# A change to a kernel

A Trainium2 kernel in raw Bass. Each change is traced through the code before it is run; then its result is given, and at the end why.

## The inputs

From the reference program:

~~~python
D_MODEL = 1024
BATCH = 1
SEQ = 256
DEPTH = 1
LRU_WIDTH = 512
LRU_BLOCKS = 8
LRU_BLOCK_DIM = LRU_WIDTH // LRU_BLOCKS
LRU_C = 8.0
CONV_WIDTH = 4
GDN_HEADS = 4
GDN_DK = 128
GDN_DV = 128
GDN_CHUNK = 64
SB_HEADS = 8
SB_DH = 64
SB_BLOCK = 128
GLA_HEADS = 4
GLA_DK = 128
GLA_DV = 128
GLA_GATE_RANK = 16
GLA_TAU = 16.0
GLA_CHUNK = 16
N_BRANCHES = 4
BRANCH_WIDTH = 512
N_EXPERTS = 16
N_GROUPS = 4
EXPERTS_PER_GROUP = N_EXPERTS // N_GROUPS
TOP_K = 2
D_EXPERT = 512
LN_EPS = 1e-5
NORM_EPS = 1e-6
DN_ALPHA = (2 * DEPTH) ** 0.25
DN_BETA = (8 * DEPTH) ** -0.25
IN_SPLITS = (
    LRU_WIDTH,
    3 * GDN_HEADS * GDN_DK,
    GDN_HEADS,
    GDN_HEADS,
    GDN_HEADS * GDN_DV,
    3 * SB_HEADS * SB_DH,
    GLA_HEADS * (2 * GLA_DK + GLA_DV),
    GLA_GATE_RANK,
    GLA_HEADS * GLA_DV,
    N_BRANCHES * D_MODEL,
)
D_IN = sum(IN_SPLITS)
_first_inputs = first_inputs
_narrow_inputs = first_inputs
DEPTH_2 = 2
N_MIXERS = 2
N_LAYERS_A = (DEPTH_2 + 1) // 2
def setup_inputs(seed=0):
    out = dict(first_inputs(seed))
    for name, value in second_inputs(seed + 1).items():
        if name != "x":
            out[name + "_2"] = value
    return out
def setup_inputs(seed=0):
    import zlib
    import numpy as np
    out = dict(_drawn_inputs(seed))
    spreads = {}
    factors = {'ada_b_2': 6.74,
     'pre_norm_2': 7.525,
     'post_norm_2': 8.0,
     'diff_lambda_2': 8.0,
     'diff_subln_2': 8.0}
    for name, (base, spread) in spreads.items():
        noise = np.random.default_rng([zlib.crc32(name.encode()), seed]).standard_normal(out[name].shape)
        drawn = base * np.exp(spread * noise) if base else spread * noise
        out[name] = __import__('jax').numpy.asarray(drawn.astype(out[name].dtype))
    for name, factor in factors.items():
        out[name] = (out[name] * factor).astype(out[name].dtype)
    return out
~~~

## The kernel

This version passes the check below. Parts that the changes do not touch are left out, as marked.

~~~python
import math
from collections import Counter
from contextlib import ExitStack
import numpy as np
import concourse.bass as bass
from concourse import mybir
F32 = mybir.dt.float32
I32 = mybir.dt.int32
F32R = mybir.dt.float32r
ALU = mybir.AluOpType
ACT = mybir.ActivationFunctionType
AX = mybir.AxisListType
S = 256
D = 1024
DT = D // 128
LRU, BRANCH, HEADS = 512, 512, 4
EXPERTS, D_EXPERT = 16, 512
GROUPS, IN_GROUP = 4, 4
# ... lines 19 to 22 left out
A_IN, DIFF_IN = 1736, 3072
# ... lines 24 to 28 left out
R = 6
UNIT = 2048
# ... lines 31 to 47 left out
BRANCH_ORDER = [0, 2, 3, 1]
PROJ_UNITS = {"a": 2, "b": 8, "c": 6, "d": 8}
STEPS = [("proj", w, u) for w in "abcd" for u in range(PROJ_UNITS[w])]
def _put(after, steps):
    k = STEPS.index(after) + 1
    STEPS[k:k] = steps
PROJ = list(STEPS)
WHOLE = 2
# ... lines 56 to 60 left out
_put(PROJ[6], [("b_conv", 1), ("b_conv", 2)])
_put(PROJ[7], [("b_conv", 3), ("b_conv", 4)])
_put(PROJ[8], [("b_conv", 5), ("b_conv", 6), ("b_silu", 0)])
_put(PROJ[9], [("b_conv", 7), ("a_gates",)])
_put(PROJ[10], [("b_conv", 8), ("b_silu", 1)])
_put(PROJ[11], [("a_mult", 0)])
_put(PROJ[12], [("a_mult", 1)])
_put(PROJ[13], [("b_conv", 9), ("b_conv", 10)])
_put(PROJ[14], [("a_scan",)])
_put(PROJ[15], [("b_conv", 11)])
_put(PROJ[16], [("b_silu", 2)])
_put(PROJ[18], [("b_norm",)])
for p in range(WHOLE, len(PROJ)):
    _put(("cols",) if p == 3 else PROJ[p - 2], [("split", p)])
for n in reversed(range(EARLY_ADA)):
    _put([s for s in STEPS if s[0] == "proj"][2 + n * 16 // EARLY_ADA], [("ada", n)])
def _weave(steps, tiles):
    out, put = [], 0
    for n, s in enumerate(steps):
# ... lines 80 to 84 left out
_MERGE = [("merge", k) for k in range(4 * DT)]
_put(("split", 23), [("c_z", 0)])
STEPS.append(_MERGE[0])
for hp in range(4):
    if hp < 3:
        STEPS.append(("c_z", hp + 1))
    STEPS += [("c_cum", hp)] + _MERGE[2 * hp + 1:min(2 * hp + 3, 8)] + [("c_out", hp)]
STEPS += [("d_gate",), ("b_pre",)] + [("ada", n, 1) for n in range(NEXT_ADA)]
STEPS += [_MERGE[8], _MERGE[9], ("d_attn",), _MERGE[10], ("d_intra",)]
STEPS += _weave([("d_chunk", c) for c in range(16)], _MERGE[11:14])
STEPS += [("d_end",), _MERGE[14], _MERGE[15], ("b_rows",), ("b_decay",), _MERGE[16], _MERGE[17], ("b_kk",), _MERGE[18],
          ("b_nat",), _MERGE[19]]
# ... lines 97 to 103 stand in the diff
        return w[k % 8 * 128:k % 8 * 128 + 128, k // 8 * 2048:k // 8 * 2048 + 2048].rearrange("(t p) n -> p t n", p=128), 1, 2048
    return w[(k - 32) * 256:(k - 32) * 256 + 256, 8192:9216].rearrange("(t p) n -> p t n", p=128), 2, 1024
def expert_units():
    out = []
    for s in range(RUNS + 1):
# ... lines 109 to 113 left out
def weight_loads(A):
    out = []
    def cols(w, c0, n):
# ... lines 117 to 123 left out
        out.append((w[r0:r0 + n, :].rearrange("(t p) n -> p t n", p=p), m, w.shape[1], p))
    def square(w):
        for r in range(0, D, 256):
            rows(w, r, 256)
    w_in, w_branch = A["w_in"][0], A["w_branch"][0]
# ... lines 129 to 135 stand in the diff
    for step, *which in STEPS:
        if step == "proj":
# ... lines 138 to 154 stand in the diff
            if half:
                mix = "dsa" if layer == 0 else "diff"
                marks["attention", layer] = len(out)
                cols(A[mix + "_w_in_2"][0], 0, A_IN if layer == 0 else DIFF_IN)
                if layer == 0:
                    for n in range(NEXT_ADA, ADA_UNITS):
                        ada(1, n)
                square(A[mix + "_w_out_2"][0])
            marks[layer, half] = len(out)
            g, u, d = (A["ffn_w_%s_2" % k][layer][half] for k in ("gate", "up", "down"))
            for c in range(0, D_FF, 256):
                c = min(c, D_FF - 256)
                cols(g, c, 256)
                cols(u, c, 256)
                rows(d, c, 256)
    return out, marks
class Line:
    def __init__(self, eng, sem, own):
        self.eng, self.sem, self.own = eng, sem, own
# ... lines 174 to 179 left out
    def tell(self, ins, name, n=1):
        self.sent[name] += n
        ins.then_inc(self.sem(name), n)
    def see(self, name, k=1):
        self.seen[name] += k
        self.eng.wait_ge(self.sem(name), self.seen[name])
# ... lines 186 to 188 left out
def build(nc, A, out):
    ctx = ExitStack()
    sems = {}
    def sem(name):
        if name not in sems:
            sems[name] = ctx.enter_context(nc.semaphore("s_" + name))
        return sems[name]
    def buf(name, *shape, dt=F32, ctx=ctx):
        return ctx.enter_context(nc.sbuf_tensor(name, list(shape), dt))
    loads, marks = weight_loads(A)
    moe = marks["moe"]
    split_no = {}
    expert_at = {u: moe + k for k, u in enumerate(expert_units())}
# ... lines 202 to 208 stand in the diff
        split_no[first + 3], split_no[first + 4], split_no[first + 2] = k + 2, k + 3, k + 4
    lo_at = {n: 2 * (k + 1) for n, k in split_no.items()}
    def lo_wait(eng, n, r=0, back=0):
        eng.wait_ge(sem("w_lo"), r * 12 + (lo_at[n] - back))
    def is_wide(n):
        return any(a <= n < a + k and (n - a) % 3 < 2 for a, k in split_runs)
# ... lines 215 to 219 left out
    def quad_ends(layer, k):
        return sum(len(QUAD_UNITS[QUADS[l][j]]) for l, j in DRAINS[:DRAINS.index((layer, k)) + 1])
    with ctx:
        merged = buf("merged", 128, DT, S)
        m0 = ExitStack()
        w_lo = buf("w_lo", 128, R, UNIT, dt=F32R, ctx=m0)
        m0.close()
        ring = buf("ring", 128, R, UNIT)
        m0 = ExitStack()
        xm_hi = buf("xm_hi", 128, DT, S, dt=F32R, ctx=m0)
        buf("xT_place", 128, DT, S, ctx=m0)
        wm_hi = buf("wm_hi", 128, 2, UNIT, dt=F32R, ctx=m0)
        m0.close()
        xs = buf("xs", 128, 2, D)
        m0 = ExitStack()
        rows_lo = buf("rows_lo", 128, 2, DT, 128, dt=F32R, ctx=m0)
        rows_hi = buf("rows_hi", 128, 2, DT, 128, dt=F32R, ctx=m0)
        m0.close()
        xT = buf("xT", 128, DT, S)
        rowbc = buf("rowbc", 128, 4, D)
# ... lines 240 to 243 left out
        wr = buf("wr", 128, DT, 16)
        router_bias = buf("router_bias", 128, 16)
        ada_row = buf("ada_row", 128, 512)
        cols = buf("cols", 128, 128)
# ... lines 248 to 252 left out
        P = ctx.enter_context(nc.psum_tensor("P", [128, 8, 512], F32))
        m0 = ExitStack()
# ... lines 255 to 261 left out
        parity = buf("parity", 128, 2, ctx=m0)
        small = buf("small", 128, 128, ctx=m0)
        wsm = buf("wsm", 128, DT, 24, ctx=m0)
        lrT = buf("lrT", 16, S, ctx=m0)
        wup = buf("wup", 16, 512, ctx=m0)
# ... lines 267 to 272 stand in the diff
        m1 = ExitStack()
        sb_q = buf("sb_q", 128, 4, S, ctx=m1)
        sb_k = buf("sb_k", 128, 4, S, ctx=m1)
        sb_v = buf("sb_v", 128, 2, 512, ctx=m1)
        gl_q = buf("gl_q", 128, 4, S, ctx=m1)
        gl_k = buf("gl_k", 128, 4, S, ctx=m1)
        m2 = ExitStack()
        wsm_parts = buf("wsm_parts", 128, 2, DT, 40, dt=F32R, ctx=m2)
        m2.close()
        gl_v = buf("gl_v", 128, 2, 512, ctx=m1)
        m2 = ExitStack()
# ... lines 284 to 289 left out
        xm_lo = buf("xm_lo", 128, DT, S, dt=F32R, ctx=m2)
        a_i, a_t, nsq = yT[1], yT[3], merged
        m2.close()
        m2 = ExitStack()
        c_zs = buf("c_zs", 128, 2, 2, 384, ctx=m2)
        c_e = buf("c_e", 128, 2, 2, 384, ctx=m2)
        c_sp = buf("c_sp", 128, 2, 2, 384, ctx=m2)
        c_w = buf("c_w", 128, 2, 2, 384, ctx=m2)
        m2.close()
        m2 = ExitStack()
# ... lines 300 to 326 stand in the diff
        m0 = ExitStack()
        hid = buf("hid", 128, 2, S, ctx=m0)
        hid_hi = buf("hid_hi", 128, 4, S, dt=F32R, ctx=m0)
        hid_lo = buf("hid_lo", 128, 4, S, dt=F32R, ctx=m0)
        x_parts = buf("x_parts", 128, 2, DT, S, dt=F32R, ctx=m0)
# ... lines 332 to 335 left out
        m1 = ExitStack()
        w_hi = buf("w_hi", 128, R, UNIT, dt=F32R, ctx=m1)
        rt = buf("rt", 128, 16, 32, ctx=m1)
        sc = buf("sc", 128, 32, ctx=m1)
        comb = buf("comb", 128, 32, ctx=m1)
        iota_i = buf("iota_i", 128, SLOTS, dt=I32, ctx=m1)
        slot_no = buf("slot_no", 128, SLOTS, ctx=m1)
        own_no = buf("own_no", 128, TILES, ctx=m1)
        srt = buf("srt", 128, 64, ctx=m1)
        tile_group = buf("tile_group", 128, 8, dt=I32, ctx=m1)
        to_slot = buf("to_slot", 128, 2, SLOTS, dt=F32R, ctx=m1)
        to_token = buf("to_token", 128, TILES, S, dt=F32R, ctx=m1)
        slot_diag = buf("slot_diag", 128, 2, 128, ctx=m1)
        own_w = buf("own_w", 128, 2, IN_GROUP, ctx=m1)
        run_w = buf("run_w", 128, RUNS, ctx=m1)
        y_hi = buf("y_hi", 128, D, dt=F32R, ctx=m1)
        y_lo = buf("y_lo", 128, D, dt=F32R, ctx=m1)
        m1.close()
        m1 = ExitStack()
        m2 = ExitStack()
# ... lines 356 to 364 left out
        m2 = ExitStack()
        buf("w_hi_again", 128, R, UNIT, ctx=m2)
        proj = buf("proj", 128, 2, DIFF_IN, ctx=m2)
# ... lines 368 to 400 left out
        def _(sp):
            for i in range(2):
                sp.dma_start(xs[:, i, :], A["x"][0][i * 128:i * 128 + 128, :]).then_inc(sem("x_rest" if i else "x_here"), 16)
# ... lines 404 to 418 left out
            for n, load in enumerate(loads):
                if n >= R:
                    sp.wait_ge(sem(after_unit[n - R][0]), after_unit[n - R][1])
# ... lines 422 to 424 left out
                if moe <= n < moe + len(expert_at):
                    sp.dma_start(ring[:, n % R, :], expert_source(*load)).then_inc(sem("unit%d" % (n % R)), 16)
                    continue
                src, m, k, p = load
                sp.dma_start(ring[0:p, n % R, 0:m * k].rearrange("p (m k) -> p m k", k=k), src)\
                  .then_inc(sem("unit%d" % (n % R)), 16)
            for i in range(2):
                sp.wait_ge(sem("x_final"), i + 1)
                sp.dma_start(out[0][i * 128:i * 128 + 128, :], xs[:, i, :]).then_inc(sem("stored"), 16)
            sp.wait_ge(sem("stored"), 32)
        @block.gpsimd
        def _(pool):
# ... lines 437 to 440 left out
            def load(dst, src, name, **kw):
                pool.dma_start(dst, src, **kw).then_inc(sem(name), 16)
# ... lines 443 to 507 left out
            def store_quad(layer, k):
                rows, p = raw_rows(layer, QUADS[layer][k])
                pool.wait_ge(sem("ada_out"), DRAINS.index((layer, k)) + 1)
                pool.dma_start(rows, ada_row[0:p:32, :]).then_inc(sem("ada_stored"), 16)
            def load_modr(layer):
                pool.wait_ge(sem("ada_stored"), 16 * (1 + DRAINS.index((layer, ADA_QUADS - 1))))
                load(modr[:, layer, :], mod_raw[layer].rearrange("(p q) -> p q", q=128), "modr_here")
            def store_mod(layer):
                g.see("modr")
                pool.dma_start(mod[layer].rearrange("(p q) -> p q", q=128), modr[:, layer, :]).then_inc(sem("mod_stored"), 16)
                pool.wait_ge(sem("mod_stored"), 16 * (layer + 1))
# ... lines 519 to 529 stand in the diff
            g.done(pool.iota(iota_i[:, 0:TILES], [[128, TILES]], 0, channel_multiplier=1))
            g.done(pool.tensor_copy(own_no[:, :], iota_i[:, 0:TILES]))
            g.mark("masks")
            for k in range(EARLY, ADA_QUADS):
                store_quad(0, k)
            load_modr(0)
            load(adab[:, :, :], A["ada_b_2"].rearrange("l (p q) -> p l q", q=128), "modr_here")
            store_mod(0)
            def mod_row(layer, k):
                return mod[layer][k * D:k * D + D]
            def load_pre(n):
# ... lines 541 to 545 left out
                load(pre_scale, mod_row(layer, 3 * sub + 1).partition_broadcast(128), "pre_here")
                load(pre_rows[:, 1, :], A["pre_norm_2"][layer][sub].partition_broadcast(128), "pre_here")
                g.see("pre_scaled")
                load(pre_shift, mod_row(layer, 3 * sub).partition_broadcast(1), "shift_here")
            load_pre(0)
            for n in range(6):
                layer, sub = n // 3, n % 3
                g.see("post_free")
                load(rowbc[:, 0, :], A["post_norm_2"][layer][sub].partition_broadcast(128), "post_here")
                load(rowbc[:, 1, :], mod_row(layer, 3 * sub + 2).partition_broadcast(128), "post_here")
# ... lines 556 to 564 left out
        def _(pe):
            t = Line(pe, sem, "pe")
            unit = [0]
            def take(ahead=0):
                n = unit[0]
                unit[0] += 1
                pe.wait_ge(sem("unit%d" % (n % R)), 16 * (n // R + 1))
                return ring[:, n % R, :]
            def mm(o, l, r, start=True, stop=True, **kw):
                return pe.matmul(o, l, r, start=start, stop=stop, **kw)
            def mm3(o, l, r, start, stop):
                mm(o, l[0], r[0], start, False)
                mm(o, l[0], r[1], False, False)
                return mm(o, l[1], r[0], False, stop)
            def turn_tile(i, ready=None, src=xs, bank=2):
                if ready:
                    t.see(ready)
                for b in range(2):
                    for k in range(4):
                        o = P[:, bank + 2 * b + i, k * 128:k * 128 + 128]
                        x = pe.transpose(o, src[:, i, (4 * b + k) * 128:(4 * b + k + 1) * 128], ident[:, :])
                    t.tell(x, "xt_psum%d" % b)
            def turn_normed(n, i):
# ... lines 588 to 596 left out
                t.see("turnable")
                for b in range(2):
                    for k in range(4):
                        c = (4 * b + k) * 128
                        x = mm(P[:, turn_bank(n) + 2 * i + b, k * 128:k * 128 + 128], h[:, i, c:c + 128], ident[:, :], start=False,
                               skip_group_check=True)
                    t.tell(x, "xt_psum%d" % b)
# ... lines 604 to 625 stand in the diff
                for k in range(2):
                    x = part(2, last[0], k, 1)
                t.tell(x, "unit_used")
                part(3, last[1], 0, 1)
                turn_first()
                t.tell(part(3, last[1], 1, 1), name)
            def proj_bank():
                k = t.sent["proj"]
                if k >= 2:
                    pe.wait_ge(sem("proj_out"), k - 1)
                return k % 2
            def whole_unit():
                w = take().rearrange("p (m n) -> p m n", n=256)
                for c in range(2):
                    bank = proj_bank()
                    for d in range(DT):
                        x = mm(P[:, bank, 0:S], w[:, d, c * 128:c * 128 + 128], xT[:, d, :], start=d == 0, stop=d == DT - 1)
                    t.tell(x, "proj")
            def split_unit(p, rows):
                n = unit[0]
                unit[0] += 1
                lo_wait(pe, n)
                w = [part.rearrange("p (m n) -> p m n", n=256) for part in (wm_hi[:, p % 2, :], w_lo[:, n % R, :])]
                for k in range(2):
                    bank, r = proj_bank(), slice(k * 128, k * 128 + 128)
                    for d in range(DT):
                        if rows:
                            x = mm3(P[:, bank, 0:256], (xm_hi[:, d, r], xm_lo[:, d, r]), [part[:, d, :] for part in w],
                                    start=d == 0, stop=d == DT - 1)
                        else:
                            x = mm3(P[:, bank, 0:S], [part[:, d, r] for part in w], (xm_hi[:, d, :], xm_lo[:, d, :]),
                                    start=d == 0, stop=d == DT - 1)
                    t.tell(x, "proj")
# ... lines 659 to 695 left out
            def p_c_z(hp):
                if hp == 0:
                    t.see("a_done")
                    pe.wait_ge(sem("b_rs"), 1)
                    pe.wait_ge(sem("proj_out"), 2 * sum(PROJ_UNITS[w] for w in "abc"))
# ... lines 701 to 729 left out
            def p_d_attn():
                t.see("d_q")
                pe.wait_ge(sem("y2"), 4)
                pe.wait_ge(sem("ada_out"), DRAINS.index((1, 0)) + 1)
# ... lines 734 to 810 left out
            def p_b_xy(lv, half):
# ... lines 812 to 814 left out
                for u in range(4 * half, 4 * half + 4):
                    o = slice((u % 4) * 128, (u % 4) * 128 + 128)
# ... lines 817 to 820 left out
            def p_b_uw():
                t.see("b_dve")
                for u in range(8):
                    o = slice((u % 4) * 128, (u % 4) * 128 + 128)
                    mm(P[:, 2 + u // 4, o], b_XT[:, u, :], b_vb[:, u, :])
                    x = mm(P[:, 4 + u // 4, o], b_kbg[:, u, :], b_XT[:, u, :])
                t.tell(x, "b_uw")
# ... lines 828 to 836 left out
            def p_b_o(c):
                i, b = c // 2, 64 * (c % 2)
                r = slice(b, b + 64)
# ... lines 840 to 844 left out
                for hh in range(4):
                    u = 4 * i + hh
                    o = P[:, 6 + hh // 2, (hh % 2) * S + c * 64:(hh % 2) * S + c * 64 + 64]
                    if c:
                        mm(o, b_S[:, (c - 1) % 2, hh, :], b_qd[:, u, r], stop=False)
                    x = mm(o, b_vn[r, hh, :], b_at[r, u, r], start=not c)
                t.tell(x, "b_o")
# ... lines 852 to 869 stand in the diff
                for c in range(4):
                    x = mm(P[:, k % 2, S:2 * S], held["w"][:, c, (d % 4) * 128:(d % 4) * 128 + 128], yT[n][:, c, :],
                           start=c == 0, stop=c == 3)
                t.tell(x, "branch_psum")
            def p_ada(n, layer=0):
                unit_no = ADA_ORDER[layer][n]
                q = min(unit_no // 8, 4)
                k = QUADS[layer].index(q)
                d = unit_no % 8 if q < 4 else 2 * (unit_no - 32)
                w = take().rearrange("p (m n) -> p m n", n=2048 if q < 4 else 1024)
                if n == 0 and layer == 0:
                    t.see("cond")
                if d == 0:
                    earlier = [m for m, (l, j) in enumerate(DRAINS[:DRAINS.index((layer, k))]) if BANKS[l][j] == BANKS[layer][k]]
                    if earlier:
                        pe.wait_ge(sem("ada_out"), earlier[-1] + 1)
                for dd in range(w.shape[1]):
                    for j in range(w.shape[2] // 512):
                        x = mm(P[32 * j:32 * j + 1, BANKS[layer][k], :], cols[:, V_C + d + dd:V_C + d + dd + 1],
# ... lines 889 to 891 left out
            def fill_ada(count):
                for _ in range(count):
                    p_ada(late_ada[0])
                    late_ada[0] += 1
            pe_steps = {"cols": p_cols, "small": p_small, "beta": p_beta, "proj": p_proj, "a_gates": p_a_gates, "b_norm": p_b_norm,
                        "c_z": p_c_z, "c_cum": p_c_cum, "c_out": p_c_out, "d_gate": p_d_gate, "d_attn": p_d_attn,
                        "d_intra": p_d_intra, "d_chunk": p_d_chunk, "d_end": p_d_end, "b_rows": p_b_rows,
                        "b_kk": p_b_kk, "b_nat": p_b_nat, "b_y": p_b_y, "b_xy": p_b_xy, "b_uw": p_b_uw, "b_w": p_b_w,
                        "b_o": p_b_o, "b_end": p_b_end, "merge": p_merge, "ada": p_ada}
            def first_mixer():
                for i in range(2):
                    pe.wait_ge(sem("x_rest" if i else "x_here"), 16)
                    turn_tile(i, bank=4)
                x_taken()
# ... lines 906 to 914 stand in the diff
                for d in range(DT):
                    if arriving and d % 4 == 0:
                        t.see("x_hi" if d else "x_hi0")
                    mm(o, x_hi[:, d, r], w[0][:, d, :], start=d == 0, stop=False)
                    mm(o, x_hi[:, d, r], w[1][:, d, :], start=False, stop=False)
                for d in range(DT):
                    if arriving and d % 4 == 0:
                        t.see("x_lo")
                    x = mm(o, x_lo[:, d, r], w[0][:, d, :], start=False, stop=d == DT - 1)
                return x
            def gate_up(f, w, gate, up, col, read):
                if read is not None:
                    pe.wait_ge(sem("hid"), read)
                for k, src in enumerate((gate, up)):
                    for d in range(DT):
                        x = mm3(P[0:w, f % 2, k * S:k * S + S], [part[:, d, col:col + w] for part in src],
                                (x_hi[:, d, :], x_lo[:, d, :]), start=d == 0, stop=d == DT - 1)
                return x
            def down(f, w, wd, row, ready, start, stop, tiles=(0, 1)):
                pe.wait_ge(sem("hid"), ready)
                for i in tiles:
                    for c in range(2):
                        x = mm3(P[:, 4 + 2 * i + c, :], [part[0:w, f, i * 128:i * 128 + 128] for part in (hid_hi, hid_lo)],
                                [part[0:w, row, c * 512:c * 512 + 512] for part in wd], start=start, stop=stop)
                return x
            def unit_at(n0, j, r, wide=256):
                lo_wait(pe, n0 + j, r)
                return [w[:, (n0 + j) % R, 0:(DT * wide if wide != D else UNIT)].rearrange("p (m n) -> p m n", n=wide)
                        for w in (w_hi, w_lo)]
            def first_tiles(n, n0, h0):
                wide = unit_at(n0, 0, 0), unit_at(n0, 1, 0)
# ... lines 946 to 954 left out
                wide = unit_at(n0, 3, 0), unit_at(n0, 4, 0)
                pe.wait_ge(sem("hid_rows"), rows + 1)
                gate_up(2, 128, wide[0], wide[1], 0, None).then_inc(sem("gu"), 1)
# ... lines 958 to 962 left out
                gate_up(3, 128, wide[0], wide[1], 128, None).then_inc(sem("gu"), 1)
# ... lines 964 to 967 left out
            def four_tiles(n0, r, h0):
                wide = [None, None]
                for f in range(4):
                    c = f // 2
                    if f % 2 == 0:
                        wide = unit_at(n0, 3 * c, r), unit_at(n0, 3 * c + 1, r)
                    gate_up(f, 128, wide[0], wide[1], (f % 2) * 128, r * 4 + (h0 + f - 1)).then_inc(sem("gu"), 1)
# ... lines 975 to 1014 left out
            def expert_unit(name, s, half):
                n = expert_at[name, s, half]
                lo_wait(pe, n)
# ... lines 1018 to 1035 left out
            def down_half(s, half):
                w = expert_unit("w_down", s, half)
                r = slice(s % 2 * 128, s % 2 * 128 + 128)
                first, last = s % IN_GROUP == 0, s % IN_GROUP == IN_GROUP - 1
# ... lines 1040 to 1050 left out
            def experts():
                turn_tile(1, "turnable")
# ... lines 1053 to 1059 left out
                for s in range(RUNS + 1):
# ... lines 1061 to 1067 left out
                    if s < RUNS:
# ... lines 1069 to 1072 left out
                        else:
                            pe.wait_ge(sem("ada_out"), DRAINS.index((0, EARLY + s)) + 1)
# ... lines 1075 to 1114 left out
            def ffn(n):
# ... lines 1116 to 1120 left out
                wide = unit_at(m, 0, 0), unit_at(m, 1, 0)
                gate_up(0, 128, wide[0], wide[1], 0, k0 - 1).then_inc(sem("gu"), 1)
                gate_up(1, 128, wide[0], wide[1], 128, k0).then_inc(sem("gu"), 1)
                held, last = unit_at(m - R, 5, 0, D), unit_at(m, 2, 0, D)
# ... lines 1125 to 1132 left out
            def turns(pieces):
                for k in range(0, len(pieces), 4):
# ... lines 1135 to 1137 left out
                    part = pieces[k:k + 4]
# ... lines 1139 to 1141 left out
            def project(sub, widths):
                for n, (u, i) in enumerate(project_order(len(widths))):
                    w, width = unit_at(unit[0] + u, 0, 0), widths[u]
                    k = t.sent["proj"]
                    pe.wait_ge(sem("proj_out"), k - 1)
                    t.tell(one_tile(P[:, k % 2, 0:width], i, [p[:, :, 256 - width:256] for p in w], arriving=u == 0), "proj")
# ... lines 1148 to 1223 left out
            def differential(sub):
# ... lines 1225 to 1231 left out
                def scores(n):
# ... lines 1233 to 1236 left out
                    else:
                        pe.wait_ge(sem("proj_out"), t.sent["proj"])
# ... lines 1239 to 1275 left out
                def ahead(u):
# ... lines 1277 to 1288 left out
        def _(act):
            a = Line(act, sem, "act")
            def f(o, i, fn, name=None, **kw):
                a.done(act.activation(o, i, fn, **kw), name)
# ... lines 1293 to 1295 left out
            def take_xT(sub=None):
                a.see("xt_psum1", 2)
                bank = 4 if sub else 6
# ... lines 1299 to 1309 left out
            def high(n0, js, r=0):
                for j in js:
                    if n0 + j in split_no:
                        slot, half = (n0 + j) % R, UNIT // 2
                        act.wait_ge(sem("unit%d" % slot), r * 16 + 16 * ((n0 + j) // R + 1))
                        for c in (0, half):
                            act.activation(w_hi[:, slot, c:c + half], ring[:, slot, c:c + half],
                                           ACT.Copy).then_inc(sem("w_hi"), 1)
# ... lines 1318 to 1325 left out
            def a_angles():
                a.see("sp_in")
                f(rope[:, :, :, :], rope[:, :, :, :], ACT.Sin)
            def a_cols():
# ... lines 1330 to 1360 left out
            def high_proj(p):
                n = marks["proj"][p]
                act.wait_ge(sem("unit%d" % (n % R)), 16 * (n // R + 1))
                for c in (0, UNIT // 2):
                    act.activation(wm_hi[:, p % 2, c:c + UNIT // 2], ring[:, n % R, c:c + UNIT // 2], ACT.Copy).then_inc(sem("w_hi"), 1)
# ... lines 1366 to 1391 left out
            def a_a_mult(half):
# ... lines 1393 to 1397 left out
            def a_a_scan():
# ... lines 1399 to 1445 left out
            def a_b_nat():
                a.see("b_nat")
                f(b_X[:, :, :], P[:, 6:8, :], ACT.Copy, "branch_act")
            def a_b_y(lv, half):
                a.see("b_Yp")
                f(b_Y[:, 4 * half:4 * half + 4, :], P[:, 2 + half, :].rearrange("p (h s) -> p h s", s=128), ACT.Copy, "b_Y")
            def a_b_uw():
                a.see("b_uw")
                f(b_u[:, :, :], P[:, 2:4, :], ACT.Copy)
                f(b_wT[:, :, :], P[:, 4:6, :], ACT.Copy, "branch_act")
            def a_b_end():
                a.see("b_o", 4)
                f(b_sq[:, :, :], P[:, 6:8, :], ACT.Square, "squares")
                a.see("square_sums")
                rsqrt(b_sq[:, :, :], P[:, 2:4, :], 1 / 128, eps_ln[:, 1:2], "branch_act")
            def a_merge(k):
                if k >= 2:
# ... lines 1463 to 1469 stand in the diff
                         "b_end": a_b_end, "merge": a_merge, "ada": a_ada}
            def table(fn):
                f(st[:, 63:64], eps_ln[:, 0:1], fn)
            def layer_norm_rs(eps=0):
# ... lines 1474 to 1488 left out
            tiles, unit = [0], [moe]
            def high_at(n):
                act.wait_ge(sem("unit%d" % (n % R)), 16 * (n // R + 1))
                for c in (0, UNIT // 2):
                    act.activation(w_hi[:, n % R, c:c + UNIT // 2], ring[:, n % R, c:c + UNIT // 2], ACT.Copy).then_inc(sem("w_hi"), 1)
            def sorted_rows(k, q, bank):
                a.see("x_sorted")
                r = slice(k % 2 * 128, k % 2 * 128 + 128)
                f(x_parts[:, :, 2 * q:2 * q + 2, r], P[:, bank, :].rearrange("p (h c s) -> p h c s", h=2, s=128), ACT.Copy, "x_taken")
            def y_high(k):
# ... lines 1499 to 1501 left out
                for c in range(2):
                    f(y_hi[:, c * 512:c * 512 + 512], P[:, 5 + c, :], ACT.Copy, "run_hi")
# ... lines 1504 to 1668 left out
            def a_differential(n):
# ... lines 1670 to 1675 left out
                def head_roots(hg, fn):
                    o = sq_o[:, hg * 512:hg * 512 + 512]
                    if fn == ACT.Ln:
                        a.see("square_sums")
                        bank = (0, 1, 2 + (a.sent["pt_out"] + 1) % 2, 4)[hg]
# ... lines 1681 to 1717 left out
        def _(dve):
            v = Line(dve, sem, "dve")
            def tt(o, x, y, op, name=None):
                v.done(dve.tensor_tensor(o, x, y, op), name)
# ... lines 1722 to 1734 left out
            def take_xT(sub=None):
                v.see("xt_psum0", 2)
                bank = 2 if sub else 4
# ... lines 1738 to 1753 left out
            def low(n0, js, r=0):
                for j in js:
                    n = n0 + j
                    if n in split_no:
                        slot, half = n % R, UNIT // 2
                        for q, c in enumerate((0, half)):
                            dve.wait_ge(sem("w_hi"), r * 12 + (2 * split_no[n] + q + 1))
                            dve.tensor_tensor(w_lo[:, slot, c:c + half], ring[:, slot, c:c + half],
                                              w_hi[:, slot, c:c + half].bitcast(F32), ALU.subtract).then_inc(sem("w_lo"), 1)
            def rope_angles():
# ... lines 1764 to 1787 left out
            def v_cols():
# ... lines 1789 to 1791 left out
                hi, lo = (wsm_parts[:, h, :, 0:32].rearrange("p d (e n) -> p d e n", e=2) for h in range(2))
# ... lines 1793 to 1824 left out
            def low_proj(p):
                n = marks["proj"][p]
                for q, c in enumerate((0, UNIT // 2)):
                    dve.wait_ge(sem("w_hi"), 2 * split_no[n] + q + 1)
                    dve.tensor_tensor(w_lo[:, n % R, c:c + UNIT // 2], ring[:, n % R, c:c + UNIT // 2],
                                      wm_hi[:, p % 2, c:c + UNIT // 2].bitcast(F32), ALU.subtract).then_inc(sem("w_lo"), 1)
            def v_a_conv(half):
                dve.wait_ge(sem("proj_out"), 4)
# ... lines 1833 to 1841 left out
            def v_a_mult(half):
# ... lines 1843 to 1848 left out
            def v_a_scan():
# ... lines 1850 to 1857 left out
            def v_b_conv(c):
                dve.wait_ge(sem("proj_out"), 5 + c)
# ... lines 1860 to 1978 left out
            def v_b_w(c):
                i, b = c // 2, 64 * (c % 2)
                r = slice(b, b + 64)
# ... lines 1982 to 1985 left out
                tt(b_vn[r, :, :], b_u[r, 4 * i:4 * i + 4, :], P[r, 2, :].rearrange("p (h s) -> p h s", s=128), ALU.subtract, "b_dve")
            def v_b_o(c):
# ... lines 1988 to 1996 left out
                if c < 2:
                    if c:
                        dve.wait_ge(sem("b_o"), c + 1)
                    tt(b_S[:, (c + 1) % 2, :, :], new, along(small[:, 92 + 4 * c:96 + 4 * c], 128), ALU.mult)
            def v_b_end():
                v.see("branch_act")
                branch_end(b_sq[:, :, :].rearrange("p a b -> p (a b)"), 6, V_NB, gate_b, yT[1], "y1")
                v.mark("b_read")
            def v_merge(k):
                d = k % DT
                v.see("sg")
                if d % 4 == 3:
                    v.mark("unit_used", 3)
                p = P[:, k % 2, S:2 * S]
                if k < DT:
                    stt(merged[:, d, :], sg[:, k % 2, :], 1.0, p, ALU.add, ALU.mult, "merged")
# ... lines 2013 to 2019 stand in the diff
                         "b_kk": v_b_kk, "b_nat": v_b_nat, "b_y": v_b_y, "b_xy": v_b_xy, "b_uw": v_b_uw,
                         "b_w": v_b_w, "b_o": v_b_o, "b_end": v_b_end, "merge": v_merge}
            def layer_affine(i, g, b, name=None):
                tt(xs[:, i, :], xs[:, i, :], rowbc[:, g, :], ALU.mult)
                tt(xs[:, i, :], xs[:, i, :], rowbc[:, b, :], ALU.add, name)
# ... lines 2025 to 2029 left out
            def row_scale(i, src, name=None):
                v.see("row_rs")
                recip(st[:, 4 + i:5 + i], st[:, 4 + i:5 + i])
                ts(xs[:, i, :], src[:, i, :], st[:, 2 * i:2 * i + 1], st[:, 4 + i:5 + i], ALU.subtract, ALU.mult, name)
            def route():
# ... lines 2035 to 2065 left out
                held, slot = srt[:, 16:24].rearrange("p (i g) -> p i g", i=2), srt[:, 24:26]
# ... lines 2067 to 2094 left out
            def hidden(k, r, h0, done=0):
# ... lines 2096 to 2098 left out
                x, hi = hid[done:128, k % 2, :], hid_hi[done:128, k, :]
# ... lines 2100 to 2102 left out
                dve.tensor_copy(hi, x).then_inc(sem("hid_part"), 1)
                dve.wait_ge(sem("hid_part"), r * 8 + (n + 2))
                dve.tensor_tensor(hid_lo[done:128, k, :], x, hi.bitcast(F32), ALU.subtract).then_inc(sem("hid"), 1)
# ... lines 2106 to 2108 left out
            def low_at(n):
                for q, c in enumerate((0, UNIT // 2)):
                    dve.wait_ge(sem("w_hi"), 2 * split_no[n] + q + 1)
                    dve.tensor_tensor(w_lo[:, n % R, c:c + UNIT // 2], ring[:, n % R, c:c + UNIT // 2],
                                      w_hi[:, n % R, c:c + UNIT // 2].bitcast(F32), ALU.subtract).then_inc(sem("w_lo"), 1)
# ... lines 2114 to 2122 left out
            tiles, unit = [0], [moe]
# ... lines 2124 to 2212 left out
            def out_rows(n, i):
                v.see("out")
                tt(h[:, i, 512:D], P[:, out_bank(n) + 1 + 2 * i, :], rowbc[:, 1, 512:D], ALU.mult, "row")
                v.see("row_rs")
                tt(h[:, i, 0:512], P[:, out_bank(n) + 2 * i, :], rowbc[:, 1, 0:512], ALU.mult)
                if i and n < 5:
                    v.mark("post_free")
# ... lines 2220 to 2241 left out
            def v_ffn(n):
# ... lines 2243 to 2249 left out
                dve.tensor_tensor(hid_lo[:, 0:2, :].rearrange("p a b -> p (a b)"), P[:, 2, :],
                                  hid_hi[:, 0:2, :].rearrange("p a b -> p (a b)").bitcast(F32), ALU.subtract).then_inc(sem("hid"), 2)
# ... lines 2252 to 2291 left out
            def v_sparse(sub):
                low(unit[0], range(2, len(SPARSE_WIDTHS)))
                dve.wait_ge(sem("proj_out"), proj_before[0] + 10)
# ... lines 2295 to 2297 left out
                dve.wait_ge(sem("proj_out"), proj_before[0] + 14)
# ... lines 2299 to 2357 left out
            def v_differential(sub):
                low(unit[0], range(2, DIFF_IN // 256 - 1))
                dve.wait_ge(sem("proj_out"), proj_before[0] + 16)
# ... lines 2361 to 2373 left out
                dve.wait_ge(sem("proj_out"), proj_before[0] + 24)
# ... lines 2375 to 2407 left out
            for i in range(2):
# ... lines 2409 to 2411 left out
                else:
                    dve.wait_ge(sem("ln_here"), 80)
# ... lines 2414 to 2416 left out
            dve.wait_ge(sem("ln_here"), 80)
# ... lines 2418 to 2435 left out
~~~

## The check

Each version is built for the chip and then run in the instruction-level simulator with its race detector on. The run must end, and the outputs must be finite and agree with the reference within bounds. A version can fail by a data race, a semaphore race, a deadlock, NaN or inf, wrong values, a read of memory that it has not written, or a refusal by the build. The simulator fills memory that was never written with NaN and refuses most reads of bytes that still belong to an earlier tile.

## Change 1, to the kernel above

~~~diff
--- before.py
+++ after.py
@@ -97,7 +97,14 @@
 STEPS += _weave([(s, lv, half) for lv in range(1, 6) for s in ("b_y", "b_xy") for half in range(2)]
                 + [("b_uw",)] + [(s, c) for c in range(4) for s in ("b_w", "b_o")] + [("b_end",)],
                 _MERGE[20:22])
-STEPS += _MERGE[22:25] + [("angles",)] + _MERGE[25:30] + [("sines",)] + _MERGE[30:32]
+_put(("b_uw",), [("tail_hi", 0), ("tail_hi", 1), ("tail_hi", 2)])
+_put(("b_o", 3), [("tail_lo", 0), ("tail_lo", 1)])
+STEPS += [("y_parts",), _MERGE[22], ("tail_lo", 2), _MERGE[23], _MERGE[24], ("tail_hi", 3), ("angles",), ("tail_lo", 3), _MERGE[25], ("tail_hi", 4),
+          ("out_parts", 0), ("tail_lo", 4), _MERGE[26], ("out_parts", 1), _MERGE[27], ("tail_hi", 5), ("out_parts", 2), ("tail_lo", 5), _MERGE[28],
+          ("tail_hi", 6), ("out_parts", 3), ("tail_lo", 6), _MERGE[29], ("tail_hi", 7), ("out_parts", 4), ("tail_lo", 7), ("sines",),
+          _MERGE[30], ("out_parts", 5), _MERGE[31], ("out_parts", 6), ("out_parts", 7), ("tail_hi", 8), ("tail_hi", 9), ("tail_lo", 8), ("tail_lo", 9)]
+TAIL = 24
+TAIL_PLACE = 3, 1, 2, 0, 1, 2, 3, 1, 2, 0
 def ada_source(A, layer, k):
     w = A["ada_w_2"][layer]
     if k < 32:
@@ -129,7 +136,7 @@
     for c, n in ((C_A, 512), (C_GDN, 1536), (C_GATE_B, 512), (C_SB, 1536), (C_GLA, 1536), (C_GATE_D, 512)):
         cols(w_in, c, n)
     projections, out = out, []
-    ada_at, proj_at = set(), []
+    ada_at, proj_at, tail_at = set(), [], []
     def ada(layer, n):
         ada_at.add(len(out))
         out.append((*ada_source(A, layer, ADA_ORDER[layer][n]), 128))
@@ -138,17 +145,20 @@
             proj_at.append(len(out))
             out.append(projections.pop(0))
         elif step == "merge":
-            b, d = BRANCH_ORDER[which[0] // DT], which[0] % DT
+            b, d, first = BRANCH_ORDER[which[0] // DT], which[0] % DT, len(out)
             if d % 4 == 0:
                 out.append((w_branch[b][:, d * 128:d * 128 + 512].rearrange("(t p) n -> p t n", p=128), 4, 512, 128))
             if d % 2 == 0:
                 cols(w_in, C_MERGE + b * D + d * 128, 256)
+            if which[0] >= TAIL:
+                tail_at += range(first, len(out))
         elif step == "ada":
             ada(which[1] if len(which) > 1 else 0, which[0])
+    tail_at += range(len(out), len(out) + 4)
     square(A["w_out"][0])
     for n in range(EARLY_ADA, ADA_UNITS):
         ada(0, n)
-    marks = {"moe": len(out), "ada": ada_at, "proj": proj_at}
+    marks = {"moe": len(out), "ada": ada_at, "proj": proj_at, "tail": tail_at}
     out += expert_units()
     for layer in range(2):
         for half in range(2):
@@ -202,7 +212,7 @@
     split_runs = [(marks[l, h], 3 * FF_GROUPS) for l in range(2) for h in range(2)]
     attention_runs = [(marks["attention", 0], -(-A_IN // 256)), (marks["attention", 1], DIFF_IN // 256)]
     for n in range(len(loads)):
-        if n in marks["proj"][WHOLE:] or any(a <= n < a + k for a, k in [(moe, len(expert_at))] + split_runs + attention_runs):
+        if n in marks["proj"][WHOLE:] or n in marks["tail"] or any(a <= n < a + k for a, k in [(moe, len(expert_at))] + split_runs + attention_runs):
             split_no[n] = len(split_no)
     for first in (split_runs[0][0], split_runs[2][0]):
         k = split_no[first]
@@ -267,6 +277,9 @@
         yT = [buf(f"yT{b}", 128, 4, S, ctx=m0) for b in range(4)]
         sg = buf("sg", 128, 2, S, ctx=m0)
         tmpm = buf("tmpm", 128, S, ctx=m0)
+        m1 = ExitStack()
+        out_lo = buf("out_lo", 128, DT, S, dt=F32R, ctx=m1)
+        m1.close()
         qkv = buf("qkv", 128, 12, S, ctx=m0)
         gate_b = buf("gate_b", 128, 4, S, ctx=m0)
         gate_d = buf("gate_d", 128, 4, S, ctx=m0)
@@ -300,27 +313,36 @@
         d_B = buf("d_B", 128, 4 * S, ctx=m2)
         d_y = buf("d_y", 128, 4 * S, ctx=m2)
         d_e = buf("d_e", 128, 4 * S, ctx=m2)
-        d_reset = buf("d_reset", 128, 4 * S, ctx=m2)
+        m3 = ExitStack()
+        d_reset = buf("d_reset", 128, 4 * S, ctx=m3)
+        m3.close()
+        d_at = buf("d_at", 128, 8, 128, ctx=m2)
         d_gl = buf("d_gl", 128, 4, 16, ctx=m2)
         d_kd = buf("d_kd", 128, 4, S, ctx=m2)
-        d_at = buf("d_at", 128, 8, 128, ctx=m2)
         d_kn = buf("d_kn", 128, 2, 8, 128, ctx=m2)
         d_S = d_B[:, :].rearrange("p (a b) -> p a b", b=512)
         m2.close()
         m1.close()
         m1 = ExitStack()
         b_r1, b_r2 = (rowbc[:, k, :].rearrange("p (a b) -> p a b", b=128) for k in range(2))
+        m2 = ExitStack()
+        tail_parts = buf("tail_parts", 128, 3, UNIT, dt=F32R, ctx=m2)
+        y_parts = buf("y_parts", 128, 2, 4, S, dt=F32R, ctx=m2)
+        out_hi = buf("out_hi", 128, DT, S, dt=F32R, ctx=m2)
+        m2.close()
         b_dm = buf("b_dm", 128, 8, 128, ctx=m1)
         b_eg = buf("b_eg", 128, 8, 128, ctx=m1)
         b_N = buf("b_N", 128, 8, 128, ctx=m1)
-        b_at = buf("b_at", 128, 8, 128, ctx=m1)
-        b_X = buf("b_X", 128, 8, 128, ctx=m1)
         b_XT = buf("b_XT", 128, 8, 128, ctx=m1)
         b_kbg = buf("b_kbg", 128, 8, 128, ctx=m1)
+        b_vb = buf("b_vb", 128, 8, 128, ctx=m1)
+        b_at = buf("b_at", 128, 8, 128, ctx=m1)
         b_kd = buf("b_kd", 128, 8, 128, ctx=m1)
-        b_vb = buf("b_vb", 128, 8, 128, ctx=m1)
+        b_X = buf("b_X", 128, 8, 128, ctx=m1)
         b_vn = buf("b_vn", 128, 4, 128, ctx=m1)
         b_S = buf("b_S", 128, 2, 4, 128, ctx=m1)
+        tail_last = buf("tail_last", 128, UNIT, dt=F32R, ctx=m1)
+        tail_hi = [tail_parts[:, 0, :], tail_parts[:, 1, :], tail_parts[:, 2, :], tail_last[:, :]]
         b_Nl, b_Y, b_u, b_wT, b_qd, b_sq = b_r1, b_r2, b_r1, b_dm, b_eg, b_X
         m1.close()
         m0.close()
@@ -519,11 +541,11 @@
             for k in range(EARLY):
                 store_quad(0, k)
             store_quad(1, 0)
-            pool.wait_ge(sem("proj_out"), 2 * len(PROJ))
-            load(xs[:, :, :], A["x"][0].rearrange("(i p) d -> p i d", p=128), "ln_here")
             pool.wait_ge(sem("b_read"), 1)
             for k, name in enumerate(("ln1_g", "ln1_b", "ln2_g", "ln2_b")):
                 load(rowbc[:, k, :], A[name][0].partition_broadcast(128), "ln_here")
+            pool.wait_ge(sem("merged"), 4 * DT)
+            load(xs[:, :, :], A["x"][0].rearrange("(i p) d -> p i d", p=128), "ln_here")
             pool.wait_ge(sem("mixed"), 1)
             g.done(pool.iota(iota_i[:, :], [[1, SLOTS]], 0, channel_multiplier=0))
             g.done(pool.tensor_copy(slot_no[:, :], iota_i[:, :]))
@@ -604,22 +626,29 @@
             def x_taken():
                 t.see("xt_dve")
                 t.see("xt_act")
-            def square_out(lhs, name, turn_first, bank=4, ahead=lambda u: None):
+            def square_out(lhs, name, turn_first, bank=4, ahead=lambda u: None, parts=None):
                 def part(u, w, k, i):
                     for c in range(2):
-                        x = mm(P[:, bank + 2 * i + c, :], lhs(2 * u + k, i), w[:, k, c * 512:c * 512 + 512],
-                               start=(u + k == 0), stop=(2 * u + k == 7))
+                        o, q = P[:, bank + 2 * i + c, :], slice(c * 512, c * 512 + 512)
+                        if parts:
+                            x = mm3(o, lhs(2 * u + k, i), [p[:, k, q] for p in w], start=(u + k == 0), stop=(2 * u + k == 7))
+                        else:
+                            x = mm(o, lhs(2 * u + k, i), w[:, k, q], start=(u + k == 0), stop=(2 * u + k == 7))
                     return x
+                def whole(u):
+                    return take().rearrange("p (m n) -> p m n", n=D)
+                unit_of = parts or whole
                 for u in range(2):
                     ahead(u)
-                    w = take().rearrange("p (m n) -> p m n", n=D)
+                    w = unit_of(u)
                     for k in range(2):
                         for i in range(2):
                             x = part(u, w, k, i)
                     t.tell(x, "unit_used")
-                last = [take().rearrange("p (m n) -> p m n", n=D) for _ in range(2)]
+                last = [unit_of(u) for u in (2, 3)] if parts is None else [None, None]
                 for u in (2, 3):
                     ahead(u)
+                    last[u - 2] = last[u - 2] or unit_of(u)
                     for k in range(2):
                         x = part(u, last[u - 2], k, 0)
                 t.tell(x, name)
@@ -852,18 +881,41 @@
             def p_b_end():
                 norm_sum(2, b_sq[:, :, :].rearrange("p a b -> p (a b)"))
             held = {}
+            def tail_unit():
+                n = unit[0]
+                unit[0] += 1
+                return n
+            def tail_weights(n, wide):
+                lo_wait(pe, n)
+                j = marks["tail"].index(n)
+                return [w.rearrange("p (m n) -> p m n", n=wide) for w in (tail_hi[TAIL_PLACE[j]], w_lo[:, n % R, :])]
+            def split_merge(bank, d, g, w):
+                g = tail_weights(g, 256)
+                for c in range(DT):
+                    mm3(P[:, bank, 0:S], [part[:, c, (d % 2) * 128:(d % 2) * 128 + 128] for part in g], (xm_hi[:, c, :], xm_lo[:, c, :]),
+                        start=c == 0, stop=c == DT - 1)
+                w = tail_weights(w, 512)
+                if d == 0:
+                    t.see("xm")
+                for c in range(4):
+                    x = mm3(P[:, bank, S:2 * S], [part[:, c, (d % 4) * 128:(d % 4) * 128 + 128] for part in w],
+                            [y_parts[:, h, c, :] for h in range(2)], start=c == 0, stop=c == 3)
+                t.tell(x, "branch_psum")
             def p_merge(k):
                 n, d = BRANCH_ORDER[k // DT], k % DT
-                if d == 0:
+                if d == 0 and k < TAIL:
                     pe.wait_ge(sem("y%d" % n), 4 if n == 2 else 1)
                 if k < 2:
                     pe.wait_ge(sem("proj_out"), t.sent["proj"] - 1 + k)
                 if d % 4 == 0:
-                    held["w"] = take().rearrange("p (m n) -> p m n", n=512)
+                    held["w"] = tail_unit() if k >= TAIL else take().rearrange("p (m n) -> p m n", n=512)
                 if d % 2 == 0:
-                    held["g"] = take().rearrange("p (m n) -> p m n", n=256)
+                    held["g"] = tail_unit() if k >= TAIL else take().rearrange("p (m n) -> p m n", n=256)
                 if k >= 2:
                     pe.wait_ge(sem("merged"), k - 1)
+                if k >= TAIL:
+                    split_merge(k % 2, d, held["g"], held["w"])
+                    return
                 for c in range(DT):
                     mm(P[:, k % 2, 0:S], held["g"][:, c, (d % 2) * 128:(d % 2) * 128 + 128], xT[:, c, :],
                            start=c == 0, stop=c == DT - 1)
@@ -906,9 +958,12 @@
                 for step, *which in STEPS:
                     if step in pe_steps:
                         pe_steps[step](*which)
-                pe.wait_ge(sem("merged"), 4 * DT)
                 t.see("b_read")
-                square_out(lambda k, i: merged[:, k, i * 128:i * 128 + 128], "mixer_out", lambda: turn_tile(0, "turnable"))
+                def out_rows(k, i):
+                    if k == 1:
+                        pe.wait_ge(sem("merged"), 4 * DT)
+                    return [part[:, k, i * 128:i * 128 + 128] for part in (out_hi, out_lo)]
+                square_out(out_rows, "mixer_out", lambda: turn_tile(0, "turnable"), ahead=lambda u: t.see("xm", 2), parts=lambda u: tail_weights(tail_unit(), D))
                 fill_ada(9)
             def one_tile(o, i, w, arriving=False):
                 r = slice(i * 128, i * 128 + 128)
@@ -1463,7 +1518,18 @@
                     act.wait_ge(sem("merged"), k - 1)
                 a.see("branch_psum")
                 f(sg[:, k % 2, :], P[:, k % 2, 0:S], ACT.Tanh, "sg", scale=0.5)
-            act_steps = {"a_mult": a_a_mult, "a_scan": a_a_scan, "sines": a_angles, "cols": a_cols,
+            def a_tail_hi(j):
+                n, hi = marks["tail"][j], tail_hi[TAIL_PLACE[j]]
+                act.wait_ge(sem("unit%d" % (n % R)), 16 * (n // R + 1))
+                for c in (0, UNIT // 2):
+                    act.activation(hi[:, c:c + UNIT // 2], ring[:, n % R, c:c + UNIT // 2], ACT.Copy).then_inc(sem("w_hi"), 1)
+            def a_y_parts():
+                act.wait_ge(sem("y1"), 1)
+                f(y_parts[:, 0, :, :], yT[1][:, :, :], ACT.Copy, "xm_hi")
+            def a_out_parts(d):
+                act.wait_ge(sem("merged"), TAIL + d + 1)
+                f(out_hi[:, d, :], merged[:, d, :], ACT.Copy, "xm_hi")
+            act_steps = {"tail_hi": a_tail_hi, "y_parts": a_y_parts, "out_parts": a_out_parts, "a_mult": a_a_mult, "a_scan": a_a_scan, "sines": a_angles, "cols": a_cols,
                          "small": a_small, "beta": a_beta, "split": high_proj, "proj": a_proj, "a_gates": a_a_gates, "b_silu": a_b_silu,
                          "b_norm": a_b_norm, "c_z": a_c_z, "c_cum": a_c_cum, "c_out": a_c_out, "d_gate": a_d_gate,
                          "d_end": a_d_end, "b_decay": a_b_decay, "b_nat": a_b_nat, "b_y": a_b_y, "b_uw": a_b_uw,
@@ -2013,7 +2079,19 @@
                 else:
                     stt(tmpm[:, :], sg[:, k % 2, :], 1.0, p, ALU.add, ALU.mult)
                     tt(merged[:, d, :], merged[:, d, :], tmpm[:, :], ALU.add, "merged")
-            dve_steps = {"a_mult": v_a_mult, "a_scan": v_a_scan, "angles": rope_angles, "cols": v_cols,
+            def v_tail_lo(j):
+                n, hi = marks["tail"][j], tail_hi[TAIL_PLACE[j]]
+                for q, c in enumerate((0, UNIT // 2)):
+                    dve.wait_ge(sem("w_hi"), 2 * split_no[n] + q + 1)
+                    dve.tensor_tensor(w_lo[:, n % R, c:c + UNIT // 2], ring[:, n % R, c:c + UNIT // 2],
+                                      hi[:, c:c + UNIT // 2].bitcast(F32), ALU.subtract).then_inc(sem("w_lo"), 1)
+            def v_y_parts():
+                v.see("xm_hi")
+                tt(y_parts[:, 1, :, :], yT[1][:, :, :], y_parts[:, 0, :, :].bitcast(F32), ALU.subtract, "xm")
+            def v_out_parts(d):
+                v.see("xm_hi")
+                tt(out_lo[:, d, :], merged[:, d, :], out_hi[:, d, :].bitcast(F32), ALU.subtract, "xm")
+            dve_steps = {"tail_lo": v_tail_lo, "y_parts": v_y_parts, "out_parts": v_out_parts, "a_mult": v_a_mult, "a_scan": v_a_scan, "angles": rope_angles, "cols": v_cols,
                          "beta": v_small, "split": low_proj, "a_conv": v_a_conv, "a_gates": v_a_gates, "b_conv": v_b_conv,
                          "b_norm": v_b_norm, "b_pre": v_b_pre, "c_z": v_c_z, "c_cum": v_c_cum, "d_gate": v_d_gate, "d_attn": v_d_attn,
                          "d_chunk": v_d_chunk, "d_end": v_d_end, "b_decay": v_b_decay,
~~~

### Trace

1. Hunks in order.
- STEPS: `tail_hi`, `tail_lo`, `y_parts` and `out_parts` are placed among merges 20 to 31; `TAIL = 24`, `TAIL_PLACE`.
- `weight_loads`: `tail_at` lists the load numbers of the last eight merges and of `w_out`.
- `build`: those loads enter `split_no`.
- Buffers: `out_lo` over `qkv`; `d_at` over `d_reset`; the `b_*` buffers are reordered; `tail_parts`, `y_parts`, `out_hi` lie over them, `tail_last` after them.
- gpsimd: the `xs` load moves behind the `rowbc` loads and waits `merged` 32.
- PE: `square_out` gains `parts`; `split_merge`; `p_merge`; `out_rows`.
- ACT and DVE: new step functions, using semaphores `w_hi`, `w_lo`, `xm_hi`, `xm`, `merged`.

2. Tail loads. Merge 24 appends w and g, 26 g, 28 w and g, 30 g: j=0..5. `tail_at += range(len(out), len(out) + 4)` precedes `square(A["w_out"][0])`, which appends four row units: j=6..9. That makes ten, matching the ten entries of `TAIL_PLACE`. They are numbered after the projections and before `moe`, so `split_no` follows the order of the ACT copies.

3. Can the ring deadlock? R=6. Merges 16..23 take six units, so j=0..2 can load after merge 19 marks 3, and j=3..5 after merge 23. j=6..8 follow merge 27 and j=9 follows merge 31, if release stays on `unit_used`. ACT reaches `tail_hi` 0..2 after `b_uw`, 3 after merge 24, 4 after 25, 5 after 27, 6 after 28, 7 after 29, and 8 and 9 after 31. Each comes after the merge that frees its slot. On DVE, `tail_lo` 0 and 1 follow `b_o` 3, 2 comes before merge 23, 3 before 25, 4 before 26 and 5 before 28. PE needs them at merges 24, 24, 26, 28, 28 and 30. No cycle.

4. Does the release still cover PE's reads? `w_lo` and `ring` are opened at the same address, so the low part overwrites the ring slot and the slot is free only after PE. The table `after_unit` is in left-out lines. The marks remain, however: `v.mark("unit_used", 3)` in `v_merge`, after `v.see("sg")`, and the `unit_used` tells in `square_out`. They fit units released by use. The table itself cannot be confirmed.

5. Reuse of the high places. Place 1 goes 1, 4, 7: `tail_hi` 4 follows `a_merge(25)`, whose `a.see("branch_psum")` proves PE finished merge 25, the last user of j=1; 7 follows merge 29. Place 2 goes 2, 5, 8: after merges 27 and 31. Place 3 goes 0, 6: after 28, while j=0 ends at 27. Place 0 goes 3, 9: after 31, the last user of j=3. All are ordered, since DVE's read of each high part came before the `w_lo` that PE awaited.

6. Overlay over `b_*`, in KiB from the base (a `b_*` of 8 by 128 is 4): dm 0, eg 4, N 8, XT 12, kbg 16, vb 20, at 24, kd 28, X 32, vn 36, S 38 to 42, `tail_last` 42 to 50. `tail_parts` 1 and 2 cover N, XT, kbg, vb. ACT writes them after `a.see("b_uw")`, and `p_b_uw` is the last printed reader of XT, kbg and vb. Place 0 covers dm (`b_wT`) and eg (`b_qd`); it is written after merge 24 on ACT, behind every `b_o`. `y_parts` covers at and kd and waits `y1`. `out_hi` covers X (`b_sq`), vn and part of S, and is written after merge 25. No early write.

7. Is `xm_lo` still alive at merge 24? It is the riskiest question. It lies past gl_v (24 KiB) behind six left-out lines. The d buffers now run d_B, d_y, d_e to 36, d_at to 40, d_gl 0.25, d_kd to 44.25, d_kn to 52.25; before, they ended at 56.25. `tail_last` ends at 50. The d shrinkage lowers exactly the writes that could reach `xm_lo`, but its start is unseen. `c_zs`, `c_e` and `c_sp` end at 42 and are started while projections still read `xm_lo`, which suggests a start of at least 42. That leaves a residual risk.

8. Is `d_at` over `d_reset` safe? `d_gate` precedes `d_attn` and `d_intra` in STEPS. The bodies are left out; by name the reset mask belongs to the scan before the attention tile. Nothing printed contradicts it.

9. `xm_hi` shares the 8 KiB of `xs`. The old load after the projections would have overwritten it. The new one is behind `pool.wait_ge(sem("merged"), 4 * DT)`; DVE's 32nd increment follows PE's final read of `xm_hi`. The printed DVE waits ask for `ln_here` 80, which is five DMAs of 16 in any order; the Trainium skill's DMA page says only the full count proves landing. `rowbc` is still behind `b_read`. Closed for the printed waits.

10. `xm` and `xm_hi` counts. `a_y_parts` sends one `xm_hi` and eight `out_parts` follow; DVE sees them one by one in the same order. DVE sends nine `xm`. PE takes one at merge 24, then `t.see("xm", 2)` for u=0..3: 1+8=9. For u=0 it has parts 0 and 1, for u=3 parts 6 and 7. This supposes the earlier uses of these names were balanced; those lines are left out.

11. `out_parts(d)` waits `merged` 25+d, the final sum for column d. Part 0 comes after merge 25 in STEPS, part 2 after 27, part 7 after 31; the needed DVE merge is always earlier in DVE order. `out_lo` over `qkv` is first written after `xm_hi`, beyond branch b.

12. PSUM. `split_merge` keeps `k % 2` and waits `merged` k-1 first. The gate group (24 matmuls) ends before the branch group's `start` in the same bank; the PSUM page says `first_mm` clears bits, not data, so the finished gate sums survive. `square_out` opens banks 4 to 7 with `start` at unit 0, one group per bank, after `b_read`.

13. Operands. Both matmul sides are F32R, weights 128 columns wide and moving widths 256 or 512. DVE subtracts with `bitcast(F32)`, as `low_proj` does. For other `square_out` callers, `last[u - 2] or unit_of(u)` keeps the taken AP if it is truthy.

14. Could later stages overwrite `out_hi`, `out_lo` or the tail weights while PE still multiplies the second row tile? Expert loads sit behind the late `ada` units, which PE takes after `square_out`. The Pool iota waits `mixed`, whose sender is unseen. Possible, not shown.

15. Weighing: no printed line gives a fault. The riskiest access is PE's read of `xm_lo` in the tail merges, which the shrinking of the d region appears meant to protect; the reads of `xm_hi` close on the `merged` 32 wait before the `xs` load. If it failed, a data race through an unseen alias would be likeliest. The forecast is a pass.

Verdict before the run: it passes the check (chance of passing: 69 in 100).

### Result

The version passed the check. It also gave the right result on a Trainium2 chip.

## Why change 1 passed

A near version failed with a semaphore race:

~~~text
SemaphoreRace: PE (I-3861) increments semaphore 108:s_unit_used from 48 to 49 and is not ordered after SP (I-199)'s wait for it >= 46, which can be met by DVE (I-14194) (incremented it to 48) and also by this update: on hardware the wait may pass after either.
~~~

From that version to this one:

~~~diff
--- before.py
+++ after.py
@@ -960,6 +960,9 @@
                         pe_steps[step](*which)
                 t.see("b_read")
-                square_out(lambda k, i: [part[:, k, i * 128:i * 128 + 128] for part in (out_hi, out_lo)], "mixer_out",
-                           lambda: turn_tile(0, "turnable"), ahead=lambda u: t.see("xm", 2), parts=lambda u: tail_weights(tail_unit(), D))
+                def out_rows(k, i):
+                    if k == 1:
+                        pe.wait_ge(sem("merged"), 4 * DT)
+                    return [part[:, k, i * 128:i * 128 + 128] for part in (out_hi, out_lo)]
+                square_out(out_rows, "mixer_out", lambda: turn_tile(0, "turnable"), ahead=lambda u: t.see("xm", 2), parts=lambda u: tail_weights(tail_unit(), D))
                 fill_ada(9)
             def one_tile(o, i, w, arriving=False):
~~~

The easiest place to break was `unit_used`, which DVE and PE both raise here. In `v_merge`, DVE runs `v.mark("unit_used", 3)` when `d % 4 == 3`; in `square_out`, PE runs `t.tell(x, "unit_used")` after its first weight unit. SP's ring loads wait on the total.

The kernel before the change put `pe.wait_ge(sem("merged"), 4 * DT)` ahead of `square_out`. The change removes it so that PE can start early; `t.see("xm", 2)` for `u = 0` proves only `out_parts` 0 and 1, that is `merged` 27, and PE's last wait before it on `merged`, in `p_merge(31)`, asks only for 30. In the near version PE's increment from 48 to 49 was therefore unordered with DVE's increment to 48, and either could meet SP's wait for 46. The rule is the message's: a wait must not be one that can be met by one increment and also by another that is ordered neither after the first nor after the wait.

In this version `out_rows` issues the same wait when `k == 1`. `part` calls `lhs(2 * u + k, i)` before that row's matmuls, so the wait precedes PE's first tell. DVE marks `unit_used` before it raises `merged` for merge 31, so 32 on `merged` proves the total already stood at 48.

In the near version PE had finished its merge reads in program order before telling, so bad data is not evident; no chip run of it is shown.

The trace in hindsight. The forecast was right. The trace did not reach the place that nearly failed. Step 4 named these two writers of `unit_used` but asked only whether they free slots late enough, and step 9 used the `merged` 32 wait on Pool, not PE's in `out_rows`. Steps 2, 3, 5, 6, 10 and 11 recount correctly: ten tail loads, nine `xm`, `tail_last` ending at 50 KiB.

Steps 4, 7, 8 and 14 rested on left-out lines: `after_unit`, the start of `xm_lo`, the `d_` bodies and the sender of `mixed`. The passing run settles those doubts for the simulator, and the chip run gave the right result.

To carry over. When a wait is narrowed or moved so that an engine starts earlier, list the increments that engine makes afterwards on a semaphore shared with another engine, and check that each is still ordered after the other engine's increments that a wait counts, or after that wait itself.
